# A change to a kernel

A Trainium2 kernel in raw Bass. Each change is traced through the code before it is run; then its result is given, and at the end why.

## The inputs

From the reference program:

~~~python
D_MODEL = 1024
BATCH = 1
SEQ = 256
DEPTH = 1
HEAD_DIM = 64
FOX_HEADS = 4
MLA_HEADS = 6
DIL_HEADS = 6
MLA_Q_RANK = 384
MLA_KV_RANK = 256
MLA_NOPE_DIM = 64
MLA_ROPE_DIM = 32
MLA_QK_DIM = MLA_NOPE_DIM + MLA_ROPE_DIM
MLA_V_DIM = 64
ROT_DIM = HEAD_DIM // 4
ROPE_THETA = 500000.0
DILATED_PATTERNS = ((128, 1), (512, 4), (2048, 16))
Q_BLOCK = 128
FOX_WIDTH = FOX_HEADS * HEAD_DIM
MLA_WIDTH = MLA_HEADS * MLA_V_DIM
DIL_WIDTH = DIL_HEADS * HEAD_DIM
MIX_WIDTH = FOX_WIDTH + MLA_WIDTH + DIL_WIDTH
MEM_TOKENS = 256
MEM_HEADS = 4
MEM_WIDTH = MEM_HEADS * HEAD_DIM
N_EXPERTS = 32
TOP_K = 4
D_EXPERT = 1024
SWIGLU_ALPHA = 1.702
SWIGLU_LIMIT = 7.0
MOE_CHUNK = 512
RMS_EPS = 1e-6
IN_SPLIT_SIZES = (FOX_WIDTH, FOX_WIDTH, FOX_WIDTH, FOX_HEADS,
                  MLA_Q_RANK, MLA_KV_RANK, MLA_ROPE_DIM,
                  DIL_WIDTH, DIL_WIDTH, DIL_WIDTH)
IN_SPLIT_POINTS = tuple(int(v) for v in np.cumsum(IN_SPLIT_SIZES)[:-1])
~~~

The reference program's inputs, by name, type and shape:

~~~text
x: float32 [1, 256, 1024]
mem: float32 [1, 256, 1024]
positions: int32 [1, 256]
g_mix: float32 [1, 1024]
w_in: float32 [1, 1024, 2596]
b_forget: float32 [1, 4]
g_qa: float32 [1, 64]
g_ka: float32 [1, 64]
g_cq: float32 [1, 384]
g_ckv: float32 [1, 256]
w_uq: float32 [1, 384, 576]
w_ukv: float32 [1, 256, 768]
g_qb: float32 [1, 96]
g_kb: float32 [1, 96]
g_qc: float32 [1, 64]
g_kc: float32 [1, 64]
g_group: float32 [1, 1024]
w_out: float32 [1, 1024, 1024]
g_xmem: float32 [1, 1024]
g_mem: float32 [1, 1024]
w_mq: float32 [1, 1024, 256]
w_mkv: float32 [1, 1024, 512]
g_qm: float32 [1, 64]
g_km: float32 [1, 64]
w_mo: float32 [1, 256, 1024]
g_ffn: float32 [1, 1024]
w_router: float32 [1, 1024, 32]
b_router: float32 [1, 32]
w_e1: float32 [1, 32, 1024, 2048]
b_e1: float32 [1, 32, 2048]
w_e2: float32 [1, 32, 1024, 1024]
b_e2: float32 [1, 32, 1024]
~~~

## The kernel

This version passes the check below. Parts that the changes do not touch are left out, as marked.

~~~python
import itertools
import math
import numpy as np
import concourse.bass as bass
from concourse import mybir
F32 = mybir.dt.float32
I32 = mybir.dt.int32
ALU = mybir.AluOpType
ACT = mybir.ActivationFunctionType
AX = mybir.AxisListType
P = 128
D = 1024
T = 256
NT = T // P
KC = D // P
HD = 64
FOX_H, MLA_H, DIL_H, MEM_H = 4, 6, 6, 4
# ... lines 18 to 22 left out
EPS = 1e-6
BIG = 1e30
E = 32
F = 1024
SLOTS = 64
MAX_ROUNDS = T // SLOTS
STEPS = E * MAX_ROUNDS
# ... lines 30 to 32 left out
COL = {}
# ... lines 34 to 37 left out
IN_W = _at
# ... lines 39 to 45 stand in the diff
W1_UNIT, W2_UNIT = 2 * F * W1_ROWS, D * W2_ROWS
AT_TURN, AT_SCATTER, AT_GATHER, AT_GATHER_TURN, AT_HIDDEN = 1, (3, 5), 4, 6, 2
B_W1, B_W2, B_SCAT, B_GATHER, B_HID = 0, 2, 3, 5, 6
def build(nc, x, mem, positions, g_mix, w_in, b_forget, g_qa, g_ka, g_cq, g_ckv, w_uq, w_ukv,
# ... lines 50 to 52 left out
    def at(name, shape, off, dt=F32):
        return nc.alloc_sbuf_tensor_at(name, shape, dt, offset=base + off)
# ... lines 55 to 63 left out
    R = 98304
    X = at("x_sb", [P, NT, D], R)
    H = at("h_sb", [P, NT, D], R + 8192)
    hT = at("h_T", [P, KC, T], R + 16384)
    proj = at("proj", [P, NT, IN_W], R + 24576)
    gain = at("gains", [P, 2, D], R + 45376)
    SG = {}
# ... lines 71 to 75 left out
    for n_, a_ in small_list:
        SG[n_] = smalls[:, small_at:small_at + a_.shape[-1]]
# ... lines 78 to 86 left out
    foxT = at("fox_T", [P, 2, 2, T], R + 82912)
    KVm = at("mem_kv", [P, NT, 512], R + 88032)
    memT = at("mem_kT", [P, 2, T], R + 92128)
# ... lines 90 to 107 stand in the diff
    b1T = at("b1_T", [P, E, 16], R + 22400)
    slot_of = at("slot_table", [P, NT, STEPS + 4], R + 40960)
    gate_of = at("gate_table", [P, NT, STEPS + 4], R + 42016)
    iota = at("iota", [P, P], R + 44160)
    pick = at("picked", [P, 3, NT], R + 44672)
# ... lines 113 to 123 left out
    PS = nc.alloc_psum_tensor("banks", [P, 8, 512], F32)
    sems = {}
    def S(name):
        if name not in sems:
            sems[name] = nc.alloc_semaphore(name)
# ... lines 129 to 135 stand in the diff
    def cols_of(kind, name):
        a = kind * NREQ + REQ_AT[name]
        return stat[:, a:a + REQ[name]]
    o = 4 * NREQ
    rowmax, rowsum, rowinv = stat[:, o:o + 4], stat[:, o + 4:o + 12], stat[:, o + 12:o + 16]
    logf, fz, fa2, cumq, fe = (stat[:, o + 16 + 8 * k:o + 24 + 8 * k].rearrange("p (t h) -> p t h", t=2)
                               for k in range(5))
    rowtmp = stat[:, 3 * NREQ:3 * NREQ + 4]
    logfb = SCR[:, 0:1024].rearrange("p (t h m) -> p t h m", t=2, h=4)
    def units():
        for h in range(FOX_H):
            r, j = 64 * (h % 2), h // 2
            yield (foxT[r:r + 64, 0, j, :], foxT[r:r + 64, 1, j, :],
# ... lines 149 to 153 left out
        for h in range(DIL_H):
            r, j = 64 * (h % 2), h // 2
# ... lines 156 to 190 stand in the diff
    blk = block.__enter__()
# ... lines 192 to 202 stand in the diff
            turned_no[name] = turn.n
            if turn.n > 4:
                pe.wait_ge(S("turned_out"), turn.n - 4)
            for k, src in enumerate(blocks):
                ins = TE.transpose(bank[0:rows, P * k:P * k + P], src, ident[:])
            ins.then_inc(S("turned"), 1)
        def turn_rows(name, src, t):
            for half in range(2):
                turn_blocks(f"{name}{t}{half}", [src[:, t, P * c:P * c + P] for c in range(4 * half, 4 * half + 4)])
        def multiply(name, lhs, rhs, n):
            bank = into(name)
            for c in range(n):
                l, r = lhs(c), rhs(c)
                ins = TE.matmul(bank[:, 0:r.shape[-1]], l, r, start=(c == 0), stop=(c == n - 1))
            ins.then_inc(S("mm_done"), 1)
        def rows(t):
            return lambda c: hT[:, c, t * P:(t + 1) * P]
        def project(n, t):
            if t == 0:
                pe.wait_ge(S(f"w_in_{n}_in"), 16)
            multiply(f"{n}{t}", rows(t), lambda c: win[n][:, c, :], KC)
# ... lines 224 to 237 stand in the diff
            u = U_OF[name]
# ... lines 239 to 246 stand in the diff
                                    start=(c == 0), stop=(c == n_ - 1))
            ins.then_inc(S("mm_done"), 1)
        def memory(name, t, a):
            multiply(f"{name}{t}", rows(t), lambda c: wmkv[:, c, a:a + 256], KC)
        def merge(name, t, half, chunks):
            multiply(f"{name}{t}{half}", lambda c: hT[:, chunks[c], t * P:(t + 1) * P],
                     lambda c: wout[:, chunks[c], 512 * half:512 * half + 512], len(chunks))
        pe.wait_ge(S("constants"), 1)
        for t in range(NT):
            pe.wait_ge(S("x_rows"), t + 1)
# ... lines 257 to 288 left out
        bank = into("cum")
# ... lines 290 to 349 left out
        q0 = COL["qc"][0]
# ... lines 351 to 385 left out
        value("d5")
        merge("wo", 1, 1, range(5))
# ... lines 388 to 442 stand in the diff
                pe.wait_ge(S("xgT_out"), i)
# ... lines 444 to 447 left out
            ins.then_inc(S("gathered"), 1)
# ... lines 449 to 468 left out
            ins.then_inc(S("scattered"), 1)
# ... lines 470 to 475 stand in the diff
            ins.then_inc(S("scattered"), 1)
        def multiply_w1(i, c):
# ... lines 478 to 484 left out
            left = xgT[:, c % 4, c // 4, :]
# ... lines 486 to 492 left out
        def multiply_w2(i, pair, last=False):
# ... lines 494 to 518 left out
        def step(i):
# ... lines 520 to 529 left out
            for k in range(KC // 2):
# ... lines 531 to 548 stand in the diff
                turn_gathered(1)
# ... lines 550 to 555 stand in the diff
            if c == AT_GATHER_TURN:
# ... lines 557 to 642 left out
    def _(pool):
        n = [0]
        def link(ins):
            n[0] += 1
            ins.then_inc(S("pool_chain"), 1)
            pool.wait_ge(S("pool_chain"), n[0])
# ... lines 649 to 658 left out
        G.affine_select(out=ident[:], in_=ident[:], pattern=[[-1, P]], compare_op=ALU.not_equal, fill=1.0,
                        base=0, channel_multiplier=1)
        G.affine_select(out=NBs[:, 0, 0:P], in_=NBs[:, 0, 0:P], pattern=[[-1, P]], compare_op=ALU.is_ge,
                        fill=BIG, base=0, channel_multiplier=1)
        G.affine_select(out=NBs[:, 0, P:], in_=NBs[:, 0, P:], pattern=[[-1, 2 * P]], compare_op=ALU.is_ge,
                        fill=BIG, base=P, channel_multiplier=1)
        G.affine_select(out=mtmp[:, 3, P:], in_=mtmp[:, 3, P:], pattern=[[1, 2 * P]], compare_op=ALU.is_ge,
                        fill=0.0, base=0, channel_multiplier=-1)
        G.affine_select(out=U[:, 0, :], in_=U[:, 0, :], pattern=[[1, P]], compare_op=ALU.is_ge, fill=0.0,
                        base=0, channel_multiplier=-1)
        G.affine_select(out=U[:, 1, :], in_=U[:, 1, :], pattern=[[1, P]], compare_op=ALU.is_ge, fill=0.0,
                        base=-1, channel_multiplier=-1).then_inc(S("constants"), 1)
# ... lines 671 to 691 left out
        q0 = COL["qc"][0]
        for t in range(NT):
# ... lines 694 to 699 left out
            last = rotate(xv, cosv, sinv, a, b, 16)
            if t == 1:
# ... lines 702 to 721 stand in the diff
                pool.wait_ge(S("hot_turned"), i)
            G.tensor_copy(pick[:, 1, :], slot_of[:, :, bass.ds(i, 1)].rearrange("p t a -> p (t a)"))
            G.tensor_copy(pick[:, 2, :], gate_of[:, :, bass.ds(i, 1)].rearrange("p t a -> p (t a)"))
            pool.drain()
            for t in range(NT):
# ... lines 727 to 733 stand in the diff
        nn = pool.value_load(more_i[0:1, 0:1], min_val=0, max_val=STEPS - E) + E
# ... lines 735 to 739 left out
    def _(act):
        turned = Banks(0)
        squares_n = [0]
        act.dma_start(gain[:, 1, :], g_mix[0].partition_broadcast(P)).then_inc(S("g_mix_in"), 16)
        act.dma_start(pos_i[:], positions[0].rearrange("(t p) -> p t", p=P),
                      allow_slow_non_contiguous=True).then_inc(S("pos_in"), 16)
        act.dma_start(gain[:, 0, :], g_mem[0].partition_broadcast(P)).then_inc(S("g_mem_in"), 16)
        def leave(name, out_ap, k, cols, rows=P):
            src = turned.next()
            assert turned.n == turned_no[name]
            act.wait_ge(S("turned"), turned.n)
            A.copy(out_ap, src[0:rows, 0:cols] if k is None else
                   src[0:rows, 0:cols].rearrange("p (a b) -> p a b", a=k)).then_inc(S("turned_out"), 1)
        def square(name, pieces):
            assert squares_n[0] == REQ_NO[name]
            if squares_n[0]:
                act.wait_ge(S("squared"), squares_n[0])
            squares_n[0] += 1
            for out_ap, in_ap, col in pieces:
                ins = A.activation(out_ap, in_ap, ACT.Square, accum_out=col) if col is not None else \
                    A.activation(out_ap, in_ap, ACT.Square)
            ins.then_inc(S("squared"), 1)
        def turned_rows(name, t):
            for half in range(2):
                leave(f"{name}{t}{half}", hT[:, 4 * half:4 * half + 4, t * P:(t + 1) * P], 4, 512)
        scored = [0]
        def p_leaves(name):
# ... lines 767 to 777 stand in the diff
                ins = A.activation(Pb[:, u % 2, a:b], Sb[:, u % 2, a:b], ACT.Exp, bias=rowmax[:, c:c + 1],
                                   accum_out=rowsum[:, 2 * (u % 4) + t:2 * (u % 4) + t + 1])
            ins.then_inc(S("exped"), 1)
# ... lines 781 to 796 left out
        for t in range(NT):
            leave(f"cq{t}", cqT[:, :, t * P:(t + 1) * P], 3, Q_RANK)
# ... lines 799 to 805 stand in the diff
        leave("fox0", foxT[:, 0], 2, 512)
        leave("fox1", foxT[:, 1], 2, 512)
        act.wait_ge(S("forget_abs"), 1)
        A.activation(fe, fe, ACT.Exp, scale=-1.0).then_inc(S("forget_exped"), 1)
        act.wait_ge(S("forget_exped"), 1)
        A.activation(fe, fe, ACT.Ln, bias=1.0).then_inc(S("forget_log"), 1)
# ... lines 812 to 876 left out
        for t in range(NT):
# ... lines 878 to 913 stand in the diff
                act.wait_ge(S("xg_turned"), i)
            A.copy(xg[:], PS[:, B_GATHER, :]).then_inc(S("xg_out"), 1)
        def xgT_leaves(i):
# ... lines 917 to 919 left out
            A.copy(xgT[:].rearrange("p q h s -> p (q h s)"), PS[:, B_GATHER, :]).then_inc(S("xgT_out"), 1)
# ... lines 921 to 925 left out
        def gate_leaves(i):
# ... lines 927 to 929 left out
            A.activation(sig[:], glu[:], ACT.Sigmoid, scale=ALPHA).then_inc(S("sig_ready"), 1)
        def y_leaves(i):
            act.wait_ge(S("w2_used"), W2_UNITS * (i + 1))
            act.wait_ge(S("scattered"), NT * (i + 1))
            A.copy(Ys[:], PS[:, B_W2, :]).then_inc(S("y_out"), 1)
        def hot_leaves(i):
            act.wait_ge(S("hot_turned"), i + 1)
# ... lines 937 to 942 stand in the diff
# ... lines 943 to 960 left out
    def _(dve):
# ... lines 962 to 967 stand in the diff
            dve.wait_ge(S("dve_chain"), chain[0])
# ... lines 969 to 993 stand in the diff
            squared(name)
            V.tensor_reduce(out_ap, src, AX.X, ALU.add).then_inc(S("squares_read"), 1)
            head_sums.n += 1
            dve.wait_ge(S("squares_read"), head_sums.n)
        head_sums.n = 0
# ... lines 999 to 1001 left out
        def gain_heads(ap, g, h, d):
            return V.tensor_tensor(ap, ap, g.unsqueeze(1).unsqueeze(1).to_broadcast([P, NT, h, d]), ALU.mult)
        def project(n, t):
            a, b, _ = CHUNKS[n]
            V.tensor_scalar(proj[:, t, a:b], take(f"{n}{t}")[:, 0:b - a], yx[:, t:t + 1], None,
                            ALU.mult).then_inc(S("mm_out"), 1)
        def memory(name, t, a):
            V.tensor_scalar(KVm[:, t, a:a + 256], take(f"{name}{t}")[:, 0:256], ym[:, t:t + 1], None,
                            ALU.mult).then_inc(S("mm_out"), 1)
# ... lines 1011 to 1026 stand in the diff
            ins.then_inc(S("scored"), 1)
        def value(name):
            u = U_OF[name]
            o_ap = ATT[u][5]
            c = 2 * (u % 2)
            b = take("value_" + name)
            link(V.reciprocal(rowinv[:, c:c + 2], rowsum[:, 2 * (u % 4):2 * (u % 4) + 2]))
            V.tensor_tensor(o_ap, b[:, 0:2 * HD].rearrange("p (t d) -> p t d", t=NT),
                            rowinv[:, c:c + 2].unsqueeze(2).to_broadcast([P, NT, HD]),
                            ALU.mult).then_inc(S("mm_out"), 1)
        def add_out(name):
            b = take(name)
            t, half = int(name[2]), int(name[3])
            ap = X[:, t, 512 * half:512 * half + 512]
            V.tensor_tensor(ap, ap, b, ALU.add).then_inc(S("mm_out"), 1)
        dve.wait_ge(S("g_mix_in"), 16)
        for t in range(NT):
            dve.wait_ge(S(f"x{t}_in"), 16)
            V.tensor_tensor(H[:, t, :], X[:, t, :], gain[:, 1, :], ALU.mult).then_inc(S("x_rows"), 1)
        ang, ki, kf, r = rope[:, 0], rope_i[:, 1], rope[:, 2], rope[:, 3]
        dve.wait_ge(S("pos_in"), 16)
        dve.wait_ge(S("constants"), 1)
        link(V.tensor_copy(kf[:, :, 0], pos_i[:]))
        link(V.tensor_tensor(ang, kf[:, :, 0:1].to_broadcast([P, NT, 16]),
                             rope[:, 7, 0:1, :].to_broadcast([P, NT, 16]), ALU.mult))
        link(V.tensor_scalar(kf, ang, 1.0 / (2 * math.pi), None, ALU.mult))
# ... lines 1053 to 1057 left out
        link(V.scalar_tensor_tensor(out=r, in0=kf, scalar=-c1, in1=ang, op0=ALU.mult, op1=ALU.add))
        link(V.scalar_tensor_tensor(out=r, in0=kf, scalar=-c2, in1=r, op0=ALU.mult, op1=ALU.add))
        link(V.scalar_tensor_tensor(out=r, in0=kf, scalar=-c3, in1=r, op0=ALU.mult, op1=ALU.add))
# ... lines 1061 to 1114 left out
                V.tensor_copy(Vb[:, t, 3 * half:3 * half + 3, :], b[:, :, NOPE:]).then_inc(S("mm_out"), 1)
# ... lines 1116 to 1186 left out
        dve.sem_inc(S("mem_k_ready"), 1)
# ... lines 1188 to 1193 left out
        value("m4")
        value("m5")
# ... lines 1196 to 1203 stand in the diff
                                          op0=ALU.mult, op1=ALU.mult)
        score("d0")
# ... lines 1206 to 1227 left out
        dve.sem_inc(S("self_done"), 1)
        squared("group_d")
        y = roots("group_d", [(0, 2, 384)])
        for t in range(NT):
# ... lines 1232 to 1309 stand in the diff
                            ALU.add).then_inc(S("added"), 1)
        def glu_sum(i):
            bias = [b1T[:, bass.ds(i % E, 1), par:16:2].rearrange("p a (h q) -> p (a q) h", h=2).unsqueeze(3)
# ... lines 1313 to 1316 left out
            V.tensor_tensor(glu[:], hidden[0], bias[0], ALU.add).then_inc(S("glu_summed"), 1)
            V.tensor_tensor(lin[:], hidden[1], bias[1], ALU.add).then_inc(S("lin_summed"), 1)
# ... lines 1319 to 1376 left out
~~~

## The check

Each version is built for the chip and then run in the instruction-level simulator with its race detector on. The run must end, and the outputs must be finite and agree with the reference within bounds. A version can fail by a data race, a semaphore race, a deadlock, NaN or inf, wrong values, a read of memory that it has not written, or a refusal by the build. The simulator fills memory that was never written with NaN and refuses most reads of bytes that still belong to an earlier tile.

## Change 1, to the kernel above

~~~diff
--- before.py
+++ after.py
@@ -39,7 +39,7 @@
 CHUNKS = {"cq": ("cq", "cq", 65536), "ckv": ("ckv", "kr", 77824), "qk": ("qa", "ka", 0), "vf": ("va", "fa", 16384),
           "qc": ("qc", "qc", 24704), "kc": ("kc", "kc", 36992), "vc": ("vc", "vc", 49280)}
 CHUNKS = {n: (COL[a][0], COL[b][1], at) for n, (a, b, at) in CHUNKS.items()}
-UNIT_NAMES = [f"{k}{h}" for k, n in (("f", FOX_H), ("m", MLA_H), ("d", DIL_H), ("x", MEM_H)) for h in range(n)]
+UNIT_NAMES = [f"{k}{h}" for k, n in (("f", FOX_H), ("m", MLA_H), ("d", DIL_H)) for h in range(n)]
 U_OF = {n: u for u, n in enumerate(UNIT_NAMES)}
 W1_ROWS, W2_ROWS = 2, 4
 W1_UNITS, W2_UNITS = KC // W1_ROWS, F // P // W2_ROWS
@@ -90,18 +90,22 @@
     NBs = at("mask_bias", [P, 2, 384], R + 94176)
     SCR = at("scratch", [P, 3072], R + 97248)
     Sb, Pb, PTb = (SCR[:, 1024 * k:1024 * k + 1024].rearrange("p (b n) -> p b n", b=2) for k in range(3))
+    Pm = at("mem_probs", [P, NT, 4 * T], R + 97248)
+    junk_row = at("squares_row", [P, D], R + 105440)
+    gcol = at("gain_columns", [P, 2, KC], R + 49472)
+    gk = at("mem_gains", [P, HD], R + 49600)
+    qstat = at("mem_stat", [P, 8, NT * MEM_H], R + 49856)
     rope = at("rope_tab", [P, 8, NT, 16], R + 109536)
     U = at("upper", [P, 3, P], R + 110560)
     ident = at("ident", [P, P], R + 113888)
     stat = at("stat", [P, 448], R + 112096)
     wmq = at("w_mq_sb", [P, KC, 256], R + 65504)
     wmo = at("w_mo_sb", [P, 2, D], R + 24576)
-    qm = at("mem_q", [P, NT, 256], R + 32768)
+    qsq = at("mem_q_squares", [P, 2, T], R + 32768)
     qmT = at("mem_qT", [P, 2, T], R + 34816)
-    om = at("mem_o", [P, NT, 256], R + 36864)
     omT = at("mem_oT", [P, 2, T], R + 38912)
     router_w = at("w_router_sb", [P, KC, E], R + 43136)
-    rt = at("route", [P, 12, NT, 36], R + 16384)
+    rt = at("route", [P, 8, NT, 36], R + 88032)
     hotg = at("hot_gate", [P, NT, P], R + 19840)
     hot = at("hot_slot", [P, NT, SLOTS], R + 20864)
     hotT = at("hot_gate_T", [P, T], R + 21376)
@@ -129,7 +133,7 @@
         return sems[name]
     V, G, A, TE = nc.vector, nc.gpsimd, nc.scalar, nc.tensor
     REQ = {"x": 2, "latents": 4, "fox": 16, "mla": 24, "mem": 2, "dil": 24, "mem_k": 8, "groups": 4, "group_d": 2,
-           "x1_0": 1, "x1_1": 1, "q0": 4, "q1": 4, "x2_0": 1, "x2_1": 1}
+           "x1_0": 1, "x1_1": 1, "x2_0": 1, "x2_1": 1}
     NREQ = sum(REQ.values())
     REQ_AT = dict(zip(REQ, itertools.accumulate(REQ.values(), initial=0)))
     REQ_NO = {n: k for k, n in enumerate(REQ)}
@@ -156,35 +160,29 @@
             yield (dilT[r:r + 64, 0, j, :], dilT[r:r + 64, 1, j, :],
                    [proj[:, t, COL["vc"][0] + 64 * h:COL["vc"][0] + 64 * h + 64] for t in range(NT)],
                    NBs[:, 1, :], HD ** -0.5, H[:, :, 640 + 64 * h:704 + 64 * h])
-    ATT = list(units()) + [(qmT[64 * (h % 2):64 * (h % 2) + 64, h // 2, :], memT[64 * (h % 2):64 * (h % 2) + 64, h // 2, :],
-            [KVm[:, t, 256 + 64 * h:320 + 64 * h] for t in range(NT)], None, HD ** -0.5,
-            om[:, :, 64 * h:64 * h + 64]) for h in range(MEM_H)]
+    ATT = list(units())
+    y2 = [cols_of(2, f"x2_{t}") for t in range(NT)]
+    q_v, q_y, q_w, q_peak, q_bias, q_sum, q_inv, x1_eps = (qstat[:, k, :] for k in range(8))
     mtmp = at("mask_tmp", [P, 8, 384], R + 24576)
     mtmp_i = at("mask_tmp_int", [P, 8, 384], R + 24576, I32)
     rope_i = at("rope_int", [P, 8, NT, 16], R + 109536, I32)
     pos_i = rope_i[:, 5, 0, 0:NT]
-    rt_gateT = at("gate_T", [E, T], R + 16384 + 8 * 72 * 4)
+    rt_gateT = at("gate_T", [E, T], R + 16384)
     def row_cols(q):
         a = P * W1_ROWS * (q // W1_ROWS) + q % W1_ROWS
         return slice(a, a + W1_ROWS * (P - 1) + 1, W1_ROWS)
     def hidden_cols(q, par):
         a = 2 * (P * W2_ROWS * (q // W2_ROWS) + q % W2_ROWS) + par
         return slice(a, a + 2 * W2_ROWS * (P - 1) + 1, 2 * W2_ROWS)
-    def order(n):
-        for s in range(n + 3):
-            if s < n:
-                yield "score", s
-            if 0 <= s - 2 < n:
-                yield "turn", s - 2
-            if 0 <= s - 3 < n:
-                yield "value", s - 3
     class Banks:
         def __init__(self, first):
             self.first, self.n = first, 0
         def next(self):
             self.n += 1
             return PS[:, self.first + (self.n - 1) % 4, :]
-    made, turned_no = {}, {}
+    made, turned_no, left_no = {}, {}, {}
+    def bank_of(name):
+        return PS[:, 4 + (made[name] - 1) % 4, :]
     def heads(ap, h):
         return ap.rearrange("p t (h d) -> p t h d", h=h)
     block = nc.Block()
@@ -192,11 +190,17 @@
     @blk.tensor
     def _(pe):
         product, turn = Banks(4), Banks(0)
-        def into(name):
+        held = [None] * 4
+        def into(name, release=None):
             bank = product.next()
             made[name] = product.n
-            if product.n > 4:
-                pe.wait_ge(S("mm_out"), product.n - 4)
+            slot = (product.n - 1) % 4
+            for sem, count in held[slot] or ():
+                pe.wait_ge(S(sem), count)
+            if release is None:
+                left_no[name] = len(left_no) + 1
+                release = [("mm_out", left_no[name])]
+            held[slot] = release
             return bank
         def turn_blocks(name, blocks, rows=P):
             bank = turn.next()
@@ -224,14 +228,14 @@
         def score(name):
             u = U_OF[name]
             q, k = ATT[u][0:2]
-            cols = 512 if name[0] == "x" else 384
+            cols = 384
             bank = into("score_" + name)
             TE.matmul(bank[:, 0:cols - 256], q[:, 0:P], k[:, 0:cols - 256], start=True, stop=True)
             TE.matmul(bank[:, cols - 256:cols], q[:, P:2 * P], k[:, 0:256], start=True,
                       stop=True).then_inc(S("mm_done"), 1)
         def turn_p(name):
             u = U_OF[name]
-            cols = 512 if name[0] == "x" else 384
+            cols = 384
             pe.wait_ge(S("exped"), u + 1)
             turn_blocks("p_" + name, [Pb[:, u % 2, a:a + P] for a in range(0, cols, P)])
         def value(name):
@@ -239,8 +243,7 @@
             v = ATT[u][2]
             pe.wait_ge(S("turned_out"), turned_no["p_" + name])
             bank = into("value_" + name)
-            n0 = 2 if name[0] == "x" else 1
-            for t, n_, at_ in ((0, n0, 0), (1, 2, n0)):
+            for t, n_, at_ in ((0, 1, 0), (1, 2, 1)):
                 for c in range(n_):
                     a = P * (at_ + c)
                     ins = TE.matmul(bank[:, HD * t:HD * t + HD], PTb[:, u % 2, a:a + P], v[c],
@@ -388,55 +391,112 @@
         pe.wait_ge(S("group_d_normed"), 1)
         for t in range(NT):
             turn_blocks(f"hd{t}", [H[:, t, P * c:P * c + P] for c in range(5, KC)])
-        for t in range(NT):
+        def out_d(t, half):
             pe.wait_ge(S("turned_out"), turned_no[f"hd{t}"])
+            merge("wd", t, half, range(5, KC))
+        def turn_x(name, added_name, t):
             for half in range(2):
-                merge("wd", t, half, range(5, KC))
-        pe.wait_ge(S("w_mq_in"), 16)
-        for t in range(NT):
-            pe.wait_ge(S("x1_rows"), t + 1)
-            turn_rows("x1_", H, t)
-            pe.wait_ge(S("turned_out"), turn.n)
-            multiply(f"q{t}", rows(t), lambda c: wmq[:, c, :], KC)
-        for t in range(NT):
-            pe.wait_ge(S("mem_q_normed"), t + 1)
-            turn_blocks(f"q{t}", [qm[:, t, P * j:P * j + P] for j in range(2)])
-        pe.wait_ge(S("turned_out"), turn.n)
-        for what, h in order(MEM_H):
-            {"score": score, "turn": turn_p, "value": value}[what](f"x{h}")
-        pe.wait_ge(S("mem_attended"), 1)
-        turn_blocks("om", [om[:, t, P * j:P * j + P] for j in range(2) for t in range(NT)])
-        pe.wait_ge(S("turned_out"), turn.n)
-        pe.wait_ge(S("w_mo_in"), 16)
-        for t in range(NT):
+                pe.wait_ge(S("mm_out"), left_no[f"{added_name}{t}{half}"])
+                turn_blocks(f"{name}{t}{half}", [X[:, t, P * c:P * c + P] for c in range(4 * half, 4 * half + 4)])
+        def queries(t):
+            bank = into(f"q{t}", [("q_left", t + 1), ("q_squared", t + 1)])
+            for j in range(2):
+                for c in range(KC):
+                    if j == 0 and c % 4 == 0:
+                        pe.wait_ge(S("turned_out"), turned_no[f"x1_{t}{c // 4}"])
+                    ins = TE.matmul(bank[:, P * j:P * j + P], wmq[:, c, P * j:P * j + P], hT[:, c, t * P:(t + 1) * P],
+                                    start=(c == 0), stop=(c == KC - 1))
+            ins.then_inc(S("mm_done"), 1)
+        def query_sums(t):
+            pe.wait_ge(S("q_squared"), t + 1)
+            bank = into(f"ss{t}")
+            for par in range(2):
+                for j in range(2):
+                    k, r = 2 * par + j, 64 * par
+                    ins = TE.matmul(bank[:, k:k + 1], qsq[r:r + 64, j, t * P:(t + 1) * P], U[r:r + 64, 2, 0:1],
+                                    start=True, stop=True)
+            ins.then_inc(S("mm_done"), 1)
+        def mem_scores(t):
+            pe.wait_ge(S("q_left"), t + 1)
+            banks = [into(f"s{par}{t}", [("mem_exped", 4 * t + 2 * par + 2)]) for par in range(2)]
+            for j in range(2):
+                for par in range(2):
+                    r = 64 * par
+                    ins = TE.matmul(banks[par][:, T * j:T * j + T], qmT[r:r + 64, j, t * P:(t + 1) * P],
+                                    memT[r:r + 64, j, :], start=True, stop=True)
+                    if j == 1:
+                        ins.then_inc(S("mm_done"), 1)
+        def turn_probs(t):
+            for par in range(2):
+                pe.wait_ge(S("probs_normed"), 2 * t + par + 1)
+                turn_blocks(f"pm{t}{par}", [Pm[:, t, 512 * par + P * k:512 * par + P * k + P] for k in range(4)])
+        def mem_values(t):
+            pe.wait_ge(S("turned_out"), turned_no[f"pm{t}1"])
+            bank = into(f"o{t}")
+            for j in range(2):
+                for c in range(2):
+                    for par in range(2):
+                        a = 256 + 64 * (2 * j + par)
+                        b = 512 * par + 256 * j + P * c
+                        ins = TE.matmul(bank[64 * par:64 * par + 64, P * j:P * j + P], KVm[:, c, a:a + 64],
+                                        H[:, t, b:b + P], start=(c == 0), stop=(c == 1))
+            ins.then_inc(S("mm_done"), 1)
+        def mem_out(t):
+            pe.wait_ge(S("mm_out"), left_no[f"o{t}"])
             for half in range(2):
                 multiply(f"mo{t}{half}", lambda c: omT[:, c, t * P:(t + 1) * P],
                          lambda c: wmo[:, c, 512 * half:512 * half + 512], 2)
-        pe.wait_ge(S("router_in"), 16)
-        for t in range(NT):
-            pe.wait_ge(S("x2_rows"), t + 1)
-            turn_rows("x2_", H, t)
-            pe.wait_ge(S("turned_out"), turn.n)
+        def route(t):
+            pe.wait_ge(S("turned_out"), turned_no[f"x2_{t}1"])
             multiply(f"router{t}", rows(t), lambda c: router_w[:, c, :], KC)
-        pe.wait_ge(S("mask_ready"), 1)
-        mask = rt[:, 5]
-        bank = into("ranks")
-        TE.matmul(bank[:, 0:E], U[:, 1, :], mask[:, 0, 0:E], start=True, stop=True)
-        TE.matmul(bank[:, E:2 * E], U[:, 2, :], mask[:, 0, 0:E], start=True, stop=False)
-        TE.matmul(bank[:, E:2 * E], U[:, 1, :], mask[:, 1, 0:E], start=False, stop=True)
-        TE.matmul(bank[:, 2 * E:3 * E], U[:, 2, :], mask[:, 0, 0:E], start=True, stop=False)
-        TE.matmul(bank[:, 2 * E:3 * E], U[:, 2, :], mask[:, 1, 0:E], start=False,
-                  stop=True).then_inc(S("mm_done"), 1)
-        pe.wait_ge(S("gate_ready"), 1)
-        turn_blocks("gates", [rt[:, 6, t, 0:E] for t in range(NT)], E)
+        out_d(0, 0)
+        out_d(0, 1)
+        out_d(1, 0)
+        turn_x("x1_", "wd", 0)
+        out_d(1, 1)
+        pe.wait_ge(S("w_mq_scaled"), 1)
+        queries(0)
+        turn_x("x1_", "wd", 1)
+        query_sums(0)
+        mem_scores(0)
+        queries(1)
+        turn_probs(0)
+        query_sums(1)
+        mem_scores(1)
+        pe.wait_ge(S("w_mo_in"), 16)
+        mem_values(0)
+        mem_out(0)
+        turn_probs(1)
+        mem_values(1)
+        turn_x("x2_", "mo", 0)
+        mem_out(1)
+        pe.wait_ge(S("router_scaled"), 1)
+        route(0)
+        turn_x("x2_", "mo", 1)
+        route(1)
         pe.wait_ge(S("b1_in"), 16)
         bank = turn.next()
         turned_no["b1"] = turn.n
-        if turn.n > 4:
-            pe.wait_ge(S("turned_out"), turn.n - 4)
+        pe.wait_ge(S("turned_out"), turn.n - 4)
         for k in range(8):
             ins = TE.transpose(bank[:, 64 * k:64 * k + 64], b1s[:, hidden_cols(k // 2, k % 2)], ident[0:64, 0:64])
         ins.then_inc(S("turned"), 1)
+        mask = rt[:, 5]
+        bank = into("ranks")
+        pe.wait_ge(S("mask_ready"), 1)
+        TE.matmul(bank[:, 0:E], U[:, 1, :], mask[:, 0, 0:E], start=True, stop=True)
+        TE.matmul(bank[:, E:2 * E], U[:, 2, :], mask[:, 0, 0:E], start=True, stop=False)
+        pe.wait_ge(S("mask_ready"), 2)
+        TE.matmul(bank[:, E:2 * E], U[:, 1, :], mask[:, 1, 0:E], start=False, stop=True).then_inc(S("mm_done"), 1)
+        def count():
+            TE.matmul(PS[:, B_HID + 1, 0:E], U[:, 2, :], mask[:, 0, 0:E], start=True, stop=False)
+            TE.matmul(PS[:, B_HID + 1, 0:E], U[:, 2, :], mask[:, 1, 0:E], start=False,
+                      stop=True).then_inc(S("counted"), 1)
+        def turn_gates():
+            pe.wait_ge(S("gate_ready"), 1)
+            for t in range(NT):
+                ins = TE.transpose(PS[0:E, B_HID, P * t:P * t + P], rt[:, 6, t, 0:E], ident[:])
+            ins.then_inc(S("gates_turned"), 1)
         def gather(i):
             pe.wait_ge(S("hot_made"), i + 1)
             if not (isinstance(i, int) and i == 0):
@@ -470,6 +530,9 @@
         def give_biases(t):
             if t:
                 pe.wait_ge(S("added"), t)
+            else:
+                pe.wait_ge(S("gateT_out"), 1)
+                pe.wait_ge(S("b2_in"), 16)
             for b in range(2):
                 ins = TE.matmul(PS[:, B_SCAT + b, :], rt_gateT[:, t * P:(t + 1) * P], b2s[:, 512 * b:512 * b + 512],
                                 start=True, stop=True)
@@ -531,18 +594,17 @@
                 multiply_w2(i - 1, k)
                 if k == AT_HIDDEN:
                     turn_hidden(i)
-        pe.wait_ge(S("tables_clear"), 1)
-        pe.wait_ge(S("b2_in"), 16)
         pe.wait_ge(S("turned_out"), turn.n)
-        pe.wait_ge(S("mask_read"), 1)
-        pe.wait_ge(S("mm_out"), product.n)
+        pe.wait_ge(S("mm_out"), len(left_no))
+        pe.wait_ge(S("rows_gained"), NT)
         gather(0)
         turn_gathered(0)
-        give_biases(0)
+        count()
+        turn_gates()
         for c in range(KC):
             multiply_w1(0, c)
-            if c == 1:
-                give_biases(1)
+            if c in (0, 2):
+                give_biases(c // 2)
             if c == AT_GATHER:
                 gather(1)
             if c == AT_GATHER_TURN:
@@ -550,6 +612,7 @@
         for c in range(KC):
             multiply_w1(1, c)
             if c == 1:
+                pe.wait_ge(S("more_known"), 1)
                 turn_hidden(0)
             if c == AT_GATHER:
                 gather(2)
@@ -702,20 +765,30 @@
                 last.then_inc(S("dil_rotated"), 1)
             else:
                 link(last)
-        pool.wait_ge(S("mm_done"), made["router1"])
+        pool.wait_ge(S("g_columns_in"), 32)
+        pool.wait_ge(S("w_mq_in"), 16)
+        G.tensor_tensor(wmq[:], wmq[:], gcol[:, 0, :].unsqueeze(2).to_broadcast([P, KC, 256]),
+                        ALU.mult).then_inc(S("w_mq_scaled"), 1)
+        pool.wait_ge(S("router_in"), 16)
+        G.tensor_tensor(router_w[:], router_w[:], gcol[:, 1, :].unsqueeze(2).to_broadcast([P, KC, E]),
+                        ALU.mult).then_inc(S("router_scaled"), 1)
         G.iota(iota[:], pattern=[[0, 2], [1, SLOTS]], base=0, channel_multiplier=0,
                allow_small_or_imprecise_dtypes=True)
         G.memset(slot_of[:], -5.0)
         G.memset(gate_of[:], 0.0).then_inc(S("tables_clear"), 1)
+        pool.wait_ge(S("g_ffn_in"), 16)
+        for t in range(NT):
+            pool.wait_ge(S("mm_out"), left_no[f"mo{t}1"])
+            G.tensor_tensor(H[:, t, :], X[:, t, :], gain[:, 0, :], ALU.mult).then_inc(S("rows_gained"), 1)
         pool.wait_ge(S("tables_clear"), 1)
         pool.wait_ge(S("tables_made"), 1)
         def hot_for_gather(i):
-            if not (isinstance(i, int) and i == 0):
-                pool.wait_ge(S("gathered"), i)
+            pool.wait_ge(S("gathered"), i)
             G.tensor_copy(pick[:, 0, :], slot_of[:, :, bass.ds(i, 1)].rearrange("p t a -> p (t a)"))
             pool.drain()
             for t in range(NT):
-                ins = G.tensor_scalar(hot[:, t, :], iota[:, 0:SLOTS], pick[:, 0, t:t + 1], None, ALU.is_equal)
+                ins = G.tensor_scalar(hot[:, t, :], iota[:, 0:SLOTS], pick[:, 0, t:t + 1], y2[t],
+                                      ALU.is_equal, ALU.mult)
             ins.then_inc(S("hot_made"), 1)
         def hot_for_scatter(i, first=False):
             if not first:
@@ -727,7 +800,6 @@
                 ins = G.tensor_scalar(hotg[:, t, :], iota[:], pick[:, 1, t:t + 1], pick[:, 2, t:t + 1],
                                       ALU.is_equal, ALU.mult)
             ins.then_inc(S("hotg_made"), 1)
-        hot_for_gather(0)
         hot_for_gather(1)
         hot_for_gather(2)
         hot_for_scatter(0, first=True)
@@ -767,11 +839,11 @@
             u = U_OF[name]
             if u >= 2:
                 act.wait_ge(S("mm_done"), made["value_" + UNIT_NAMES[u - 2]])
-            cols = 512 if name[0] == "x" else 384
+            cols = 384
             leave("p_" + name, PTb[:, u % 2, 0:cols], None, cols)
         def exps(name):
             u = U_OF[name]
-            cols = 512 if name[0] == "x" else 384
+            cols = 384
             act.wait_ge(S("scored"), u + 1)
             for t, (a, b) in enumerate([(0, cols - 256), (cols - 256, cols)]):
                 c = 2 * (u % 2) + t
@@ -799,7 +871,10 @@
         leave("ckv", ckvT[:], 2, 512)
         act.wait_ge(S("fox_ready"), 1)
         square("fox", [(SCR[:, 0:1024].rearrange("p (t n) -> p t n", t=2), proj[:, :, 0:512], None)])
-        act.dma_start(gain[:, 1, :], g_xmem[0].partition_broadcast(P)).then_inc(S("g_xmem_in"), 16)
+        act.wait_ge(S("x_rows"), NT)
+        for k, g in ((0, g_xmem), (1, g_ffn)):
+            act.dma_start(gcol[:, k, :], g[0].rearrange("(c p) -> p c", p=P),
+                          allow_slow_non_contiguous=True).then_inc(S("g_columns_in"), 16)
         act.wait_ge(S("mla_ready"), 1)
         act.wait_ge(S("squares_read"), 1)
         square("mla", [(SCR[:, 0:2304], QKb[:].rearrange("p w t h d -> p (w t h d)"), None)])
@@ -878,36 +953,49 @@
             leave(f"hd{t}", hT[:, 5:8, t * P:(t + 1) * P], 3, 384)
         act.wait_ge(S("group_d_normed"), 1)
         act.dma_start(gain[:, 0, :], g_ffn[0].partition_broadcast(P)).then_inc(S("g_ffn_in"), 16)
-        for t in range(NT):
-            act.wait_ge(S("x1_ready"), t + 1)
-            square(f"x1_{t}", [(SCR[:, 1024 * t:1024 * t + 1024], X[:, t, :], cols_of(0, f"x1_{t}"))])
-        for t in range(NT):
-            act.wait_ge(S("mm_done"), made[f"wd{t}1"])
-            turned_rows("x1_", t)
-        for t in range(NT):
-            act.wait_ge(S("mem_q_ready"), t + 1)
-            square(f"q{t}", [(SCR[:, 256 * t:256 * t + 256], qm[:, t, :], None)])
-        for t in range(NT):
-            leave(f"q{t}", qmT[:, :, t * P:(t + 1) * P], 2, 256)
-        for s in range(MEM_H + 2):
-            if s >= 2:
-                p_leaves(f"x{s - 2}")
-            if s < MEM_H:
-                if s >= 2:
-                    act.wait_ge(S("turned"), turned.n)
-                exps(f"x{s}")
-        leave("om", omT[:], 2, 512)
-        for t in range(NT):
-            act.wait_ge(S("x2_ready"), t + 1)
-            square(f"x2_{t}", [(SCR[:, 1024 * t:1024 * t + 1024], X[:, t, :], cols_of(0, f"x2_{t}"))])
-        for t in range(NT):
+        def query_squares(t):
+            act.wait_ge(S("mm_done"), made[f"q{t}"])
+            A.activation(qsq[:, :, t * P:(t + 1) * P], bank_of(f"q{t}")[:, 0:2 * P].rearrange("p (j n) -> p j n", j=2),
+                         ACT.Square).then_inc(S("q_squared"), 1)
+        def mem_exps(t):
+            act.wait_ge(S("probs_scaled"), t + 1)
+            for par in range(2):
+                for j in range(2):
+                    k = 4 * t + 2 * par + j
+                    A.activation(Pm[:, t, 512 * par + T * j:512 * par + T * j + T],
+                                 bank_of(f"s{par}{t}")[:, T * j:T * j + T], ACT.Exp, bias=q_bias[:, k:k + 1],
+                                 scale=q_y[:, k:k + 1], accum_out=q_sum[:, k:k + 1]).then_inc(S("mem_exped"), 1)
+        def probs_leave(t):
+            for par in range(2):
+                leave(f"pm{t}{par}", H[:, t, 512 * par:512 * par + 512], None, 512)
+        def square_row(name, t, last):
+            act.wait_ge(S("mm_out"), left_no[last])
+            square(name, [(junk_row[:], X[:, t, :], cols_of(0, name))])
+        act.wait_ge(S("mm_done"), made["wd01"])
+        turned_rows("x1_", 0)
+        square_row("x1_0", 0, "wd01")
+        query_squares(0)
+        act.wait_ge(S("mm_done"), made["wd11"])
+        turned_rows("x1_", 1)
+        square_row("x1_1", 1, "wd11")
+        mem_exps(0)
+        query_squares(1)
+        probs_leave(0)
+        mem_exps(1)
+        probs_leave(1)
+        act.wait_ge(S("mm_done"), made["q1"])
+        for t in range(NT):
+            square_row(f"x2_{t}", t, f"mo{t}1")
             turned_rows("x2_", t)
+        act.wait_ge(S("mm_done"), made["router1"])
+        leave("b1", b1T[:].rearrange("p e (h k) -> p k (e h)", h=2), 8, 512)
         act.wait_ge(S("logits_ready"), 1)
         for t in range(NT):
             ins = A.activation(rt[:, 4, t, 0:E], rt[:, 0, t, 0:E], ACT.Exp, bias=rt[:, 2, t, 0:1])
         ins.then_inc(S("gates_exped"), 1)
-        leave("gates", rt_gateT[:], None, 256, E)
-        leave("b1", b1T[:].rearrange("p e (h k) -> p k (e h)", h=2), 8, 512)
+        def gates_leave():
+            act.wait_ge(S("gates_turned"), 1)
+            A.copy(rt_gateT[:], PS[0:E, B_HID, 0:T]).then_inc(S("gateT_out"), 1)
         def xg_leaves(i):
             act.wait_ge(S("gathered"), i + 1)
             if not (isinstance(i, int) and i == 0):
@@ -937,6 +1025,7 @@
             A.copy(hotT[:], PS[:, B_SCAT, 0:T]).then_inc(S("hotT_out"), 1)
         xg_leaves(0)
         xgT_leaves(0)
+        gates_leave()
         xg_leaves(1)
         hidden_leaves(0)
         xgT_leaves(1)
@@ -962,6 +1051,7 @@
         product = Banks(4)
         chain = [0]
         req = [0]
+        left = [0]
         def link(ins):
             chain[0] += 1
             ins.then_inc(S("dve_chain"), 1)
@@ -969,25 +1059,30 @@
         def take(name):
             bank = product.next()
             assert made[name] == product.n
+            if name in left_no:
+                left[0] += 1
+                assert left_no[name] == left[0]
             dve.wait_ge(S("mm_done"), product.n)
             return bank
         def after_leaving():
-            dve.wait_ge(S("mm_out"), product.n)
+            dve.wait_ge(S("mm_out"), left[0])
         def roots(name, parts):
             assert REQ_NO[name] == req[0]
             req[0] += 1
             ss, v, y, w = (cols_of(kind, name) for kind in range(4))
-            v_bits, y_bits, w_bits = (ap.bitcast(I32) for ap in (v, y, w))
             for a, b, count in parts:
                 ins = V.tensor_scalar(v[:, a:b], ss[:, a:b], 1.0 / count, EPS, ALU.mult, ALU.add)
             link(ins)
+            newton(v, y, w)
+            return y
+        def newton(v, y, w):
+            v_bits, y_bits, w_bits = (ap.bitcast(I32) for ap in (v, y, w))
             link(V.tensor_scalar(w_bits, v_bits, 1, None, ALU.logical_shift_right))
             link(V.tensor_scalar(y_bits, w_bits, -1.0, float(0x5f3759df), ALU.mult, ALU.add))
             for _ in range(3):
                 link(V.tensor_tensor(w, y, y, ALU.mult))
                 link(V.scalar_tensor_tensor(out=w, in0=w, scalar=-0.5, in1=v, op0=ALU.mult, op1=ALU.mult))
                 link(V.scalar_tensor_tensor(out=y, in0=w, scalar=1.5, in1=y, op0=ALU.add, op1=ALU.mult))
-            return y
         def squared(name):
             dve.wait_ge(S("squared"), REQ_NO[name] + 1)
         def head_sums(name, src, out_ap):
@@ -1011,16 +1106,13 @@
         def score(name):
             u = U_OF[name]
             nb, scale = ATT[u][3:5]
-            cols = 512 if name[0] == "x" else 384
+            cols = 384
             c = 2 * (u % 2)
             b = take("score_" + name)
             if u >= 2:
                 dve.wait_ge(S("exped"), u - 1)
-            if nb is None:
-                V.tensor_scalar(Sb[:, u % 2, 0:cols], b[:, 0:cols], scale, None, ALU.mult).then_inc(S("mm_out"), 1)
-            else:
-                V.scalar_tensor_tensor(out=Sb[:, u % 2, 0:cols], in0=b[:, 0:cols], scalar=scale, in1=nb,
-                                       op0=ALU.mult, op1=ALU.subtract).then_inc(S("mm_out"), 1)
+            V.scalar_tensor_tensor(out=Sb[:, u % 2, 0:cols], in0=b[:, 0:cols], scalar=scale, in1=nb,
+                                   op0=ALU.mult, op1=ALU.subtract).then_inc(S("mm_out"), 1)
             after_leaving()
             for t, (a, e) in enumerate([(0, cols - 256), (cols - 256, cols)]):
                 ins = V.tensor_reduce(rowmax[:, c + t:c + t + 1], Sb[:, u % 2, a:e], AX.X, ALU.max, negate=True)
@@ -1196,8 +1288,10 @@
         after_leaving()
         dve.sem_inc(S("self_done"), 1)
         kv = heads(KVm[:, :, 0:256], MEM_H)
+        link(V.scalar_tensor_tensor(out=gk[:], in0=SG["g_km"], scalar=HD ** -0.5, in1=SG["g_qm"],
+                                    op0=ALU.mult, op1=ALU.mult))
         scale_heads(kv, y, MEM_H, HD)
-        gain_heads(kv, SG["g_km"], MEM_H, HD).then_inc(S("mem_keys_normed"), 1)
+        gain_heads(kv, gk[:], MEM_H, HD).then_inc(S("mem_keys_normed"), 1)
         memory("mem_v", 1, 256)
         def norm_group(t, a, e, y):
             return V.scalar_tensor_tensor(out=H[:, t, a:e], in0=H[:, t, a:e], scalar=y, in1=gain[:, 0, a:e],
@@ -1232,78 +1326,104 @@
             ins = norm_group(t, 640, 1024, y[:, t:t + 1])
         ins.then_inc(S("group_d_normed"), 1)
         add_out("wo11")
-        def add_and_norm(kind, product_name, g, left, after, sem):
-            for t in range(NT):
-                for half in range(2):
-                    add_out(f"{product_name}{t}{half}")
-                after_leaving()
-                dve.sem_inc(S(after), 1)
-                squared(f"{kind}{t}")
-                y = roots(f"{kind}{t}", [(0, 1, D)])
-                if t == 0:
-                    dve.wait_ge(S("turned"), turned_no[left])
-                V.scalar_tensor_tensor(out=H[:, t, :], in0=X[:, t, :], scalar=y, in1=gain[:, g, :],
-                                       op0=ALU.mult, op1=ALU.mult).then_inc(S(sem), 1)
-        dve.wait_ge(S("g_xmem_in"), 16)
-        add_and_norm("x1_", "wd", 1, "hd1", "x1_ready", "x1_rows")
-        for t in range(NT):
-            V.tensor_copy(qm[:, t, :], take(f"q{t}")[:, 0:256]).then_inc(S("mm_out"), 1)
+        def shift(t):
+            squared(f"x1_{t}")
+            req[0] += 1
+            link(V.tensor_scalar(x1_eps[:, t:t + 1], cols_of(0, f"x1_{t}"), EPS / D, EPS * EPS, ALU.mult, ALU.add))
+        def query_leaves(t):
+            b = take(f"q{t}")[:, 0:2 * P].rearrange("p (j n) -> p j n", j=2)
+            V.tensor_copy(qmT[:, :, t * P:(t + 1) * P], b).then_inc(S("q_left"), 1)
+        def query_roots(t):
+            a = slice(4 * t, 4 * t + 4)
+            b = take(f"ss{t}")
+            V.tensor_scalar(q_v[:, a], b[:, 0:4], 1.0 / HD, x1_eps[:, t:t + 1], ALU.mult,
+                            ALU.add).then_inc(S("mm_out"), 1)
             after_leaving()
-            dve.sem_inc(S("mem_q_ready"), 1)
-            head_sums(f"q{t}", SCR[:, 256 * t:256 * t + 256].rearrange("p (h d) -> p h d", h=MEM_H),
-                      cols_of(0, f"q{t}"))
-            y = roots(f"q{t}", [(0, MEM_H, HD)])
-            q4 = qm[:, t, :].rearrange("p (h d) -> p h d", h=MEM_H)
-            link(V.tensor_tensor(q4, q4, y.unsqueeze(2).to_broadcast([P, MEM_H, HD]), ALU.mult))
-            V.tensor_tensor(q4, q4, SG["g_qm"].unsqueeze(1).to_broadcast([P, MEM_H, HD]),
-                            ALU.mult).then_inc(S("mem_q_normed"), 1)
-        for what, h in order(MEM_H):
-            if what == "score":
-                score(f"x{h}")
-            if what == "value":
-                value(f"x{h}")
-        after_leaving()
-        dve.sem_inc(S("mem_attended"), 1)
-        dve.wait_ge(S("g_ffn_in"), 16)
-        add_and_norm("x2_", "mo", 0, "x1_11", "x2_ready", "x2_rows")
+            newton(q_v[:, a], q_y[:, a], q_w[:, a])
+        def mem_peaks(t):
+            for par in range(2):
+                k = 4 * t + 2 * par
+                b = take(f"s{par}{t}").rearrange("p (j m) -> p j m", j=2)
+                ins = V.tensor_reduce(q_peak[:, k:k + 2], b, AX.X, ALU.max, negate=True)
+            link(ins)
+            a = slice(4 * t, 4 * t + 4)
+            V.tensor_tensor(q_bias[:, a], q_peak[:, a], q_y[:, a], ALU.mult).then_inc(S("probs_scaled"), 1)
+        def mem_norm(t):
+            for par in range(2):
+                k = 4 * t + 2 * par
+                dve.wait_ge(S("mem_exped"), k + 2)
+                link(V.reciprocal(q_inv[:, k:k + 2], q_sum[:, k:k + 2]))
+                p = Pm[:, t, 512 * par:512 * par + 512].rearrange("p (j m) -> p j m", j=2)
+                V.tensor_tensor(p, p, q_inv[:, k:k + 2].unsqueeze(2).to_broadcast([P, 2, T]),
+                                ALU.mult).then_inc(S("probs_normed"), 1)
+        def mem_values(t):
+            V.tensor_copy(omT[:, :, t * P:(t + 1) * P],
+                          take(f"o{t}")[:, 0:2 * P].rearrange("p (j n) -> p j n", j=2)).then_inc(S("mm_out"), 1)
         L, top, rep, ex, mask, gate, rank = rt[:, 0], rt[:, 1], rt[:, 3], rt[:, 4], rt[:, 5], rt[:, 6], rt[:, 7]
-        for t in range(NT):
-            V.tensor_tensor(L[:, t, 0:E], take(f"router{t}")[:, 0:E], SG["b_router"], ALU.add).then_inc(S("mm_out"), 1)
-        link(V.memset(L[:, :, E:], 3e38))
-        for t in range(NT):
-            ins = V.max(out=top[:, t, 0:8], in_=L[:, t, :])
-        link(ins)
-        for t in range(NT):
-            V.match_replace(out=rep[:, t, :], in_to_replace=top[:, t, 0:8], in_values=L[:, t, :], imm_value=-3e38)
+        def choose(t):
+            V.scalar_tensor_tensor(out=L[:, t, 0:E], in0=take(f"router{t}")[:, 0:E], scalar=y2[t], in1=SG["b_router"],
+                                   op0=ALU.mult, op1=ALU.add).then_inc(S("mm_out"), 1)
+            after_leaving()
+            link(V.max(out=top[:, t, 0:8], in_=L[:, t, :]))
+            link(V.match_replace(out=rep[:, t, :], in_to_replace=top[:, t, 0:8], in_values=L[:, t, :], imm_value=-3e38))
+            V.tensor_tensor(mask[:, t, 0:E], L[:, t, 0:E], rep[:, t, 0:E], ALU.not_equal).then_inc(S("mask_ready"), 1)
+        for t in range(NT):
+            for half in range(2):
+                add_out(f"wd{t}{half}")
+        shift(0)
+        query_leaves(0)
+        query_roots(0)
+        mem_peaks(0)
+        shift(1)
+        query_leaves(1)
+        mem_norm(0)
+        query_roots(1)
+        mem_peaks(1)
+        mem_values(0)
+        mem_norm(1)
+        add_out("mo00")
+        add_out("mo01")
+        mem_values(1)
+        V.memset(L[:, :, E:], 3e38)
+        add_out("mo10")
+        squared("x2_0")
+        roots("x2_0", [(0, 1, D)])
+        add_out("mo11")
+        choose(0)
+        squared("x2_1")
+        roots("x2_1", [(0, 1, D)])
+        choose(1)
+        b = take("ranks")
+        dve.wait_ge(S("mask_ready"), 2)
+        link(V.scalar_tensor_tensor(out=rank[:, :, 0:E], in0=b[:, 0:2 * E].rearrange("p (t e) -> p t e", t=NT),
+                                    scalar=1.0, in1=mask[:, :, 0:E], op0=ALU.add, op1=ALU.mult))
+        dve.sem_inc(S("mm_out"), 1)
+        dve.wait_ge(S("tables_clear"), 1)
+        link(V.tensor_scalar(slot_of[:, :, 0:E], rank[:, :, 0:E], -1.0, None, ALU.add))
+        for t in range(NT):
+            ins = V.tensor_scalar(hot[:, t, :], iota[:, 0:SLOTS], slot_of[:, t, 0:1], y2[t], ALU.is_equal, ALU.mult)
+        ins.then_inc(S("hot_made"), 1)
         V.tensor_scalar(rt[:, 2, :, 0:1], top[:, :, 4:5], -1.0, None, ALU.mult).then_inc(S("logits_ready"), 1)
-        dve.wait_ge(S("logits_ready"), 1)
-        V.tensor_tensor(mask[:, :, 0:E], L[:, :, 0:E], rep[:, :, 0:E], ALU.not_equal).then_inc(S("mask_ready"), 1)
-        dve.wait_ge(S("mask_ready"), 1)
+        for r in range(1, MAX_ROUNDS):
+            V.tensor_scalar(slot_of[:, :, E * r:E * r + E], rank[:, :, 0:E], -1.0 - SLOTS * r, None, ALU.add)
         dve.wait_ge(S("gates_exped"), 1)
         link(V.tensor_tensor(ex[:, :, 0:E], ex[:, :, 0:E], mask[:, :, 0:E], ALU.mult))
         link(V.tensor_reduce(rt[:, 2, :, 8], ex[:, :, 0:E], AX.X, ALU.add))
         link(V.reciprocal(rt[:, 2, :, 9], rt[:, 2, :, 8]))
         V.tensor_tensor(gate[:, :, 0:E], ex[:, :, 0:E], rt[:, 2, :, 9:10].to_broadcast([P, NT, E]),
                         ALU.mult).then_inc(S("gate_ready"), 1)
-        b = take("ranks")
-        link(V.scalar_tensor_tensor(out=rank[:, :, 0:E], in0=b[:, 0:2 * E].rearrange("p (t e) -> p t e", t=NT),
-                                    scalar=1.0, in1=mask[:, :, 0:E], op0=ALU.add, op1=ALU.mult))
+        dve.wait_ge(S("gate_ready"), 1)
+        for r in range(MAX_ROUNDS):
+            ins = V.tensor_copy(gate_of[:, :, E * r:E * r + E], gate[:, :, 0:E])
+        ins.then_inc(S("tables_made"), 1)
         most = rt[:, 2, 0, 12:20]
-        link(V.tensor_reduce(most[:, 0:1], b[:, 2 * E:3 * E], AX.X, ALU.max))
+        dve.wait_ge(S("counted"), 1)
+        link(V.tensor_reduce(most[:, 0:1], PS[:, B_HID + 1, 0:E], AX.X, ALU.max))
         for r in range(1, MAX_ROUNDS):
             ins = V.tensor_scalar(most[:, r:r + 1], most[:, 0:1], SLOTS * r + 0.5, float(E), ALU.is_gt, ALU.mult)
         link(ins)
-        dve.sem_inc(S("mm_out"), 1)
         link(V.tensor_tensor(most[:, 4:5], most[:, 1:2], most[:, 2:3], ALU.add))
         V.tensor_tensor(more_i[:], most[:, 4:5], most[:, 3:4], ALU.add).then_inc(S("more_known"), 1)
-        dve.wait_ge(S("more_known"), 1)
-        dve.sem_inc(S("mask_read"), 1)
-        dve.wait_ge(S("tables_clear"), 1)
-        dve.wait_ge(S("gate_ready"), 1)
-        for r in range(MAX_ROUNDS):
-            V.tensor_scalar(slot_of[:, :, E * r:E * r + E], rank[:, :, 0:E], -1.0 - SLOTS * r, None, ALU.add)
-            ins = V.tensor_copy(gate_of[:, :, E * r:E * r + E], gate[:, :, 0:E])
-        ins.then_inc(S("tables_made"), 1)
         def add(i, t, first=B_SCAT):
             dve.wait_ge(S("scattered"), NT * (i + 1) + t + 1)
             V.tensor_tensor(X[:, t, :], X[:, t, :], PS[:, first:first + 2, :].rearrange("p b n -> p (b n)"),
~~~

### Trace

**Step 1, hunks in order.**
- Memory units leave UNIT_NAMES and ATT; `order` goes; widths become 384.
- New tiles: Pm, junk_row, gcol, gk, qstat and qsq. `rt` moves to R+88032 with 8 rows and `rt_gateT` to R+16384.
- REQ loses q0 and q1.
- `into` gets per-slot releases; `left_no` counts mm_out.
- PE tail is rewritten: transposed queries, squares summed by matmul, scores, probabilities, values, router, ranks, count and gates.
- Bias matmuls move to c = 0 and 2, and more_known guards turn_hidden(0).
- Pool scales w_mq and router_w, clears the tables earlier, and makes H = X*g_ffn; `hot` carries y2.
- ACT loads gain columns and does squares, exps and gates_leave.
- DVE gets `newton`, shift, query and peak helpers, `choose`, and makes the first `hot`.

**Step 2, addresses.** gain is R+45376..53568, and its half 1 starts at 49472. gcol takes 49472..49536, gk 49600..49856, qstat 49856..50112. Who still reads g_mix there? DVE does, under `x_rows`, and ACT runs `act.wait_ge(S("x_rows"), NT)` before the column DMAs. Pm covers 97248..105440 and junk_row 105440..109536, exactly SCR. Old Pb and PTb readers are PE instructions before wd, and ACT waits on wd results first. qsq is 32768..34816, between wmo and qmT. stat needs 4*90+16+40 = 416 of 448 columns.

**Step 3, rt over KVm.** rt takes 8*2*36*4 = 2304 bytes, 88032..90336, inside KVm. Could a value matmul still be reading? The first rt write is `V.memset(L[:, :, E:], 3e38)`, after DVE `mem_values(1)`, whose take waits mm_done for o1. PE has then read all values. rt_gateT covers hT chunk 0; its writer waits `gates_turned`, issued after both router products. hot, hotg and b1T are written after router1 is done.

**Step 4, product banks.** Let wd00 be product a. Then wd11 = a+3, q0 = a+4, ss0 = a+5, s00 = a+6, s10 = a+7, q1 = a+8, ss1 = a+9, s01 = a+10, s11 = a+11, o0 = a+12, mo00 = a+13, mo01 = a+14, o1 = a+15, mo10 = a+16, mo11 = a+17, router0, router1 and ranks. DVE takes in the same order. Reuse: q1 waits q_left 1 and q_squared 1; s01 waits mem_exped 2; s11 waits 4; o0 waits q_left 2 and q_squared 2; mo01 waits 6; o1 waits 8. mem_exped gets four increments per t, two per bank, so the counts fit. DVE's peaks of those banks precede `probs_scaled`, which ACT waits on.

**Step 5, deadlock, first tile.** PE queries(0) needs the x1_0 leaves. ACT makes them after mm_done wd01, already issued. query_sums(0) needs q_squared 1; ACT first needs mm_out for wd01, which DVE gives after waiting only for products already issued. mem_scores(0) needs q_left 1. ACT leaves x1_1 before mem_exps(0), and PE turned x1_1 before the sums. No cycle.

**Step 6, second tile and end.** turn_probs(0) needs mem_norm(0), which DVE reaches after query_leaves(1); q1 is already issued. query_sums(1) needs ACT's second squares, which precede probs_leave(0). mem_values(0) needs pm01, left before mem_exps(1). mem_out(0) needs mm_out for o0; DVE reaches it after ss1 and s11, both issued. mem_values(1) needs mem_norm(1), after DVE's o0 copy. x2_1's square needs mo11, added after x2_0's square. Turn order on PE and ACT agrees: x1_0, x1_1, pm0, pm1, x2_0, x2_1, b1. Request numbers run x1_0 = 9 to x2_1 = 12, with shift adding two.

**Step 7, arithmetic.** With raw q, the normaliser is 1/sqrt(mean(q²)+EPS*(ss/D+EPS)); shift computes `EPS / D` times ss plus `EPS * EPS`. Head 2j+par sits at partition 64*par, column block j; ss column 2*par+j matches q_y. gk carries both head gains and the 1/8. The bias is minus max times y, with y positive. H block 512par+256j+128c holds token tile c of that head, as mem_values reads it. Its two interleaved accumulation groups write partitions 0..63 and 64..127. The Trainium skill's PSUM page makes start-clearing act per bank and quadrant, so neither wipes the other. Router logits get y2 afterwards and the gathered rows get it through `hot`.

**Step 8, the q bank.** Can ACT and DVE read it together? Both `query_squares` and `query_leaves` wait only on mm_done of that product, and nothing orders the two. The PSUM page says a ScalarE read and a VectorE read of one bank and quadrant collide on silicon. No bytes are written, so as a data race it does not qualify, and PE's reuse waits on both. Whether the check's detector counts two reads as a bank conflict is not printed. This stays an open risk.

**Step 9, query_sums.** Its four one-column matmuls use rows 0..63 and then 64..127 into one bank, while mem_scores gives each row half its own bank. The same page calls two row tiles in one bank and quadrant a collision, and silent at one or two columns. The columns are disjoint and the engine is one queue; a model executing PE in order gives the right sums. Also open.

**Step 10, tables and Pool.** hot_made 1 comes from DVE. Pool's next waits `gathered` 1, which PE signals after waiting hot_made 1, so the increments are ordered. Iota and memsets now follow router_in instead of router1. slot_of is 40960..42016 and iota 44160..44672, over dead-or-not proj columns; router_w also lies on proj, but its DMA's wait is left out. H is regained after mm_out for mo{t}1, later than the PE reads of o{t}. gather(0) waits `rows_gained`.

**Step 11, dispatch start.** Count uses bank 7 and gates bank 6 after `mm_out` reaches len(left_no), when ranks is read. ACT copies the gates before give_biases(0) passes `gateT_out`. turn_hidden(0) waits `more_known`, incremented after DVE read bank 7. give_biases(1) waits added 1; DVE needs only counted, scattered 1 from give_biases(0) and earlier signals to get there. mask, top and rep are each linked or waited for.

**Step 12, weighing.** No certain failure follows. The likeliest fault is a bank conflict reported at q0, first met there, then at ss0. The riskiest new overlap, rt on KVm, is closed by DVE's take of o1. Expected result: the version passes, with the shared-bank accesses as the main doubt.

Verdict before the run: it passes the check (chance of passing: 61 in 100).

### Result

The version failed with a data race.

~~~text
PsumBankConflict: PSUM bank conflict (core 0): Activation READ(banks) and the earlier DVE READ(banks) both use PSUM bank 7, partitions 0-31, and nothing orders them: the earlier instruction is DVE instruction #300 and engine Activation is only synchronized with DVE instructions through #296.
Prior Instruction I-2576 : DVE TensorCopy wait:S[mm_done]>=72 out=[dt.float32@mem_qT_95_set:[[512, 128], [256, 2], [1, 128]]] in=[dt.float32@banks_set+3584:[[4096, 128], [1, 256]]]  update:S[q_left]++1
Current Instruction I-1840 : ACT Activation wait:S[mm_done]>=72 out=[dt.float32@mem_q_squares_94_set:[[512, 128], [256, 2], [1, 128]]] in=[dt.float32@banks_set+3584:[[4096, 128], [1, 256]], 0, 1, 0] func=ActivationFunctionType.Square  update:S[q_squared]++1
~~~

## Trying a fix

Step 8 found it. DVE #300 is the I-2576 copy in `query_leaves(0)`, ACT's I-1840 is the square in `query_squares(0)`; both wait only for `mm_done` 72 and read bank 7. ACT must wait for `q_left`, for both tiles; #296 is too early.

~~~diff
--- before.py
+++ after.py
@@ -955,4 +955,5 @@
         act.dma_start(gain[:, 0, :], g_ffn[0].partition_broadcast(P)).then_inc(S("g_ffn_in"), 16)
         def query_squares(t):
+            act.wait_ge(S("q_left"), t + 1)
             act.wait_ge(S("mm_done"), made[f"q{t}"])
             A.activation(qsq[:, :, t * P:(t + 1) * P], bank_of(f"q{t}")[:, 0:2 * P].rearrange("p (j n) -> p j n", j=2),
~~~

The count t + 1 is reached when DVE's copy of that tile has completed, so the two reads are ordered. No cycle appears: `query_leaves(0)` needs only x1_0's square and q0; `query_leaves(1)` needs x1_1's square, q1 and the first peaks, all before ACT's second squares. Score banks are already ordered by `probs_scaled`. The doubt left is the two row halves that `query_sums` sends to one bank, plus overlaps resting on left-out lines. Chance of passing: 77 in 100.

The patched version failed with a data race.

~~~text
PsumBankConflict: PSUM bank conflict (core 0): PE WRITE(banks) and the earlier PE WRITE(banks) both use PSUM bank 4, partitions 0-31, and nothing orders them: the earlier instruction is PE instruction #479 and engine PE is only synchronized with PE instructions through #469. PSUM collision: two Tensor Engine matmuls from different row tiles (stationary operands at SBUF partitions 0 and 64, tiling mode 64x128) write the same PSUM bank quadrant (partitions 0-127 and 0-127) without ordering. The PE array runs different row tiles of one tiling mode concurrently; on trn2 this is NRT error 1004 (PSUM_COLLISION) at 4 or more fp32 columns per matmul and silently wrong sums at 1-2 columns. Order the two with a semaphore wait, or put them on different banks. (neuron-cc's scheduler fences such pairs, in a pass concourse does not run; Tile serializes the accesses to each PSUM bank.)
[cut]
~~~

### A second try, on top of the first

The first try's fault is gone: the bank 7 report no longer shows, and another that it hid does. Its PE pair is in `query_sums`, as step 9 feared. Product q0 sits in bank 7, so ss0 is next, in bank 4. There par 0 multiplies `qsq` rows 0 to 63 and par 1 rows 64 to 127, the message's stationary partitions 0 and 64, each writing all 128 partitions of one column. Earlier #479 is a par 0 matmul; the last PE instruction known finished is #469. Queue order does not separate different row tiles of one tiling mode. A repair must make par 1 wait for par 0's completion. A semaphore on par 0's second matmul does so and keeps the one bank that `query_roots` reads as four columns. The printed `mem_scores` already gives each half its own bank; `mem_values` contracts all 128 rows.

~~~diff
--- before.py
+++ after.py
@@ -412,8 +412,12 @@
             bank = into(f"ss{t}")
             for par in range(2):
+                if par:
+                    pe.wait_ge(S("half_summed"), t + 1)
                 for j in range(2):
                     k, r = 2 * par + j, 64 * par
                     ins = TE.matmul(bank[:, k:k + 1], qsq[r:r + 64, j, t * P:(t + 1) * P], U[r:r + 64, 2, 0:1],
                                     start=True, stop=True)
+                if not par:
+                    ins.then_inc(S("half_summed"), 1)
             ins.then_inc(S("mm_done"), 1)
         def mem_scores(t):
~~~

Each call signals once, after both par 0 matmuls, and waits for t + 1 before par 1, so the two row tiles never overlap in the bank. The signal precedes the wait on the same queue, so no deadlock arises, and `mm_done` still counts one per product. The new semaphore name is used nowhere printed. What remains is later code that no run has reached: table tiles over old regions, the moved `rt`, and numeric bounds. Chance of passing: 77 in 100.

The patched version passed the check.

The last run confirms both cures together in the check, not on a chip; the semaphore was never run without the `q_left` wait. They give up overlap: ACT's read with DVE's, and the `par` 1 matmuls with `par` 0. "A repair must make par 1 wait" is too narrow: the message also offers different banks. So is "ACT must wait for `q_left`": DVE could wait for `q_squared`.

## Why change 1 failed

The rule of the Trainium skill's PSUM page is that two different engines may not access one bank and quadrant at once, reads against reads included. A second fault showed after the first: two row tiles of one tiling mode may not write one bank and quadrant unordered.

Before the change ACT squared `qm` in SBUF after `mem_q_ready`, and DVE summed the squares, so neither access pair existed. On a chip an overlap of the readers gives status 1004 and wrong data; row tiles writing one column each give silently wrong sums.

The trace in hindsight. Step 8 found the exact pair and then discounted it to an open risk: "No bytes are written, so as a data race it does not qualify". The check reported the bank conflict as a data race, and the skill's PSUM page lists ScalarE-read with VectorE-read as a collision. That was enough to forecast a failure.

Step 9 named a second fault and left it "Also open". The second run stopped on it, once the first was cured: PE's single queue does not close it.

Step 12 is wrong in "No certain failure follows": it ranked two named, unclosed conflicts below a pass. The bank, slot and stat counts of steps 2 and 4 hold.

To carry over. When a change makes two engines access one PSUM bank and quadrant, even if both only read, look for an order between the two accesses; a shared wait on the producer and separate releases to TensorE do not order two readers. Matmuls from different row tiles of one tiling mode into one bank and quadrant need a semaphore wait or an explicit drain between them, or different banks.
